# A change to a kernel

A Trainium2 kernel in raw Bass. Each change is traced through the code before it is run; then its result is given, and at the end why.

## The inputs

From the reference program:

~~~python
D_MODEL = 1024
BATCH = 1
SEQ = 256
DEPTH = 2
N_MIXERS = 2
N_RET = (DEPTH + 1) // 2
N_LRU = DEPTH // 2
RET_HEADS = D_MODEL // 256
RET_DK = 256
RET_DV = 2 * RET_DK
RET_QK_W = RET_HEADS * RET_DK
RET_V_W = RET_HEADS * RET_DV
RET_CHUNK = 128
ROPE_BASE = 10000.0
LRU_WIDTH = 1536
LRU_BLOCK = 256
LRU_BLOCKS = LRU_WIDTH // LRU_BLOCK
LRU_CONV = 4
LRU_C = 8.0
D_FF = ((8 * D_MODEL // 3 + 255) // 256) * 256
NORM_EPS = 1e-6
DEPTH_2 = 1
GRID_W = 64
CTX_LEN = 256
D_SSD = D_MODEL
SSD_HEADDIM = 64
SSD_HEADS = D_SSD // SSD_HEADDIM
SSD_GROUPS = 4
SSD_HEADS_PER_GROUP = SSD_HEADS // SSD_GROUPS
SSD_STATE = 128
CONV_W = 5
CHUNK = 128
CONV_DIM = D_SSD + 2 * SSD_GROUPS * SSD_STATE
D_FOURIER = D_MODEL // 2
FOURIER_GROUPS = 4
FOURIER_CH = D_FOURIER // FOURIER_GROUPS
D_MIX = D_SSD + D_FOURIER
D_PROJ = D_SSD + CONV_DIM + 2 * SSD_HEADS + D_FOURIER
N_EXPERT_GROUPS = 4
EXPERTS_PER_GROUP = 8
N_EXPERTS = N_EXPERT_GROUPS * EXPERTS_PER_GROUP
TOP_K_INNER = 2
def setup_inputs(seed=0):
    out = dict(first_inputs(seed))
    for name, value in second_inputs(seed + 1).items():
        if name != "x":
            out[name + "_2"] = value
    return out
def setup_inputs(seed=0):
    import zlib
    import numpy as np
    out = dict(_drawn_inputs(seed))
    spreads = {}
    factors = {'lru_gate_b': 14.461,
     'ctx_2': 4.232,
     'norm1_2': 2.885,
     'conv_b_2': 8.0,
     'd_skip_2': 200.0,
     'ssd_norm_2': 3.546,
     'b_rg_2': 21.957,
     'b_re_2': 18.345,
     'norm2_2': 3.251}
    for name, (base, spread) in spreads.items():
        noise = np.random.default_rng([zlib.crc32(name.encode()), seed]).standard_normal(out[name].shape)
        drawn = base * np.exp(spread * noise) if base else spread * noise
        out[name] = jnp.asarray(drawn.astype(out[name].dtype))
    for name, factor in factors.items():
        out[name] = (out[name] * factor).astype(out[name].dtype)
    return out
~~~

## The kernel

This version passes the check below. Parts that the changes do not touch are left out, as marked.

~~~python
from contextlib import ExitStack
import numpy as np
import concourse.bass as bass
from concourse import mybir
F32 = mybir.dt.float32
F32R = mybir.dt.float32r
I32 = mybir.dt.int32
ALU = mybir.AluOpType
ACT = mybir.ActivationFunctionType
AX_X = mybir.AxisListType.X
P = 128
T = 256
# ... lines 13 to 30 left out
NE = NG * NJ
# ... lines 32 to 35 left out
BPC = 8
CHUNK = BPC * P
SPLIT = 3
RING = 6
# ... lines 40 to 64 left out
SLOT = [u % DENSE_SLOTS for u in range(DENSE)]
TURN = [SLOT[:u].count(SLOT[u]) for u in range(DENSE)]
DENSE_USES = [SLOT.count(i) for i in range(RING)]
# ... lines 68 to 82 left out
EXPERT_UNITS = 3 * NE
BODY = 24
# ... lines 85 to 119 left out
for _m in range(KX):
    _seq.append(("ssd_xs", _m))
    _seq.append(("turn_b", _m) if _m < TURN_LAG else ("turn", _m - TURN_LAG))
for _m in range(KB // 2):
    _seq.append(("ssd_b", _m))
    _seq.append(("turn", KX - TURN_LAG + _m))
# ... lines 126 to 155 left out
def two_blocks(nc, a, out):
    ctx = ExitStack()
    with ctx:
        def sb(name, shape, dt=F32):
            x = ctx.enter_context(nc.sbuf_tensor(name, shape, dt))
            base[name] = nc.sbuf_base - 4 * int(np.prod(shape[1:]))
# ... lines 162 to 168 left out
        ring = [sb(f"ring{s}", [P, UNIT]) for s in range(RING)]
# ... lines 170 to 283 left out
        slot_full = [sem(f"slot_full{i}") for i in range(RING)]
        x_in = [sem(f"x_in{j}") for j in range(4)]
        first_in = [sem(f"first_in{j}") for j in range(4)]
        slot_used = [sem(f"slot_used{i}") for i in range(RING)]
        bank_full = [sem(f"bank_full{i}") for i in range(ROT)]
        bank_read = [sem(f"bank_read{i}") for i in range(ROT)]
        s = {n: sem(n) for n in (
            "ld_vec", "rtok_full", "rtok_ready", "g_ready", "gate_hi", "gate_lo",  "ld_glob", "ld_ret", "ld_ssd", "ld_ctx", "ld_wdt", "ld_wfour", "ld_route", "four_hi_ready", "y_hi_ready", "y_lo_ready", "dev_ready", "rtk_ready", "bias_ready",
            "ones_set", "csil_zero", "csil_ready", "w_hi_ready", "w_lo_ready", "chunk_used", "in_hi_ready", "in_lo_ready",
            "sq_ready", "osq_ready", "osum_ready", "sum_ready", "silu_ready", "hid_ready", "gy_ready", "pool_ready", "pool_step", "stats_full", "rstd_ready", "scaled_ready", "h_ready", "x_ready", "rope_done",
            "on_ready", "omv_ready", "osd_ready", "pads_zero", "uc_ready", "tap_ready", "lsp_dve", "lsp_act", "a_ready",
            "th_ready", "lsq_arg", "lsq_ready", "g_done", "go_hi_ready", "go_ready", "mod_full", "wt_ready", "ctx_sum", "ctx_full", "ctx_dev", "ctx_rstd", "ctx_v", "ctx_w", "ctx_hi_ready", "ctx_lo_ready", "coef_ready", "wdt_hi_ready", "wdt_lo_ready", "center_ready", "x_mod",
            "dt_dve", "dt_act", "dt_ready", "xw_ready", "xd_ready", "rl_ready", "cl_ready", "ce_ready", "dec_ready",
            "m_ready", "y_ready", "exp_arg", "exp_ready", "msk_ready", "count_full", "route_ready", "moe_init",
            "eq_ready", "sel_ready", "gath_full", "xg_ready", "sc_full", "sc_free", "gu_full", "gs_ready",
            "hs_ready", "ht_full", "ht_ready", "y_full", "yp_ready", "ylo_ready", "thi_ready", "gcol_ready", "out_done", "held_in", "dve_step", "act_step")}
        def bank(t):
            return ps[:, t % ROT, :]
        def await_room(pe, t):
            if t >= ROT:
                pe.wait_ge(bank_read[t % ROT], t // ROT)
        def await_full(eng, t):
            eng.wait_ge(bank_full[t % ROT], t // ROT + 1)
        def await_read(eng, t):
            eng.wait_ge(bank_read[t % ROT], t // ROT + 1)
        def chunks_by(name, j):
            first, count = CHUNK_AT[name]
            if name == "ret_v":
                return first + 4 * (j + 1) + 2
            if name == "ret_out" or name.startswith("ffn_out"):
                return min(first + -(-2 * (j + 1) * (KV if name == "ret_out" else KF) // BPC) + 2, CHUNK_AT["mix_out"][0])
            if name in OUTER and j < 4:
                return first + 10 + j // 2
            upto = first + 2 * (j + 1) + 2
            return min(upto, first + count) if name == "lru_y" else upto
        def await_unit(eng, u):
            if u:
                eng.wait_ge(slot_full[SLOT[u]], 16 * (TURN[u] + (SLOT[u] != 0)))
            else:
                for j in range(4):
                    eng.wait_ge(first_in[j], 16)
        OUTPUTS = ("ret_out", "ffn_out0", "lru_out", "ffn_out1")
        NORMS = [("ret", 0), ("x", 0), ("ffn", 0), ("x", 1), ("lru", 0), ("x", 2), ("ffn", 1), ("x", 3), ("v", 0), ("h", 0),
                 ("h", 1)]
        def await_norm(eng, n):
            kind, i = NORMS[n]
            if kind == "ffn":
                await_read(eng, TILE[f"ffn_in{i}", KF - 1])
            elif kind == "ret":
                eng.wait_ge(s["rope_done"], 2 * HEADS)
            elif kind == "lru":
                eng.wait_ge(s["pool_ready"], KL)
            elif kind == "v":
                eng.wait_ge(s["scaled_ready"], KD)
            else:
                eng.wait_ge(s["h_ready"] if kind == "h" else s["x_ready"], KD * (i + 1))
        block = ctx.enter_context(nc.Block())
        @block.sync
        def _(sp):
            sp.dma_start(vec[:, :], a["vec"]).then_inc(s["ld_vec"], 16)
            for j, piece in enumerate(("x", "w", "x", "w", "x", "x", "w", "w")):
                if piece == "x":
                    n = (0, None, 1, None, 2, 3)[j]
                    sp.dma_start(X[:, 2 * n:2 * n + 2, :], a["x"][:, 2 * n:2 * n + 2, :]).then_inc(x_in[n], 16)
                else:
                    n = (None, 0, None, 1, None, None, 2, 3)[j]
                    part = slice(n * CHUNK, (n + 1) * CHUNK)
                    sp.dma_start(ring[0][:, part], a["dense"][0][:, part]).then_inc(first_in[n], 16)
            for u in range(1, DENSE):
                if TURN[u]:
                    sp.wait_ge(slot_used[SLOT[u]], TURN[u])
                if u == DENSE - 1:
                    await_full(sp, TILE["state", SG_ - 1])
                sp.dma_start(ring[SLOT[u]][:, :], a["dense"][u]).then_inc(slot_full[SLOT[u]], 16)
            def load_expert(n, unit):
                i = EXPERT_SLOT[n]
                sp.dma_start(ring[i][:, :], a["experts"][bass.ds(unit, 1)].rearrange("u p n -> (u p) n")).then_inc(
                    slot_full[i], 16)
            def expert_rest(done):
                def turn(b, first):
                    for n in range(first, RING):
# ... lines 365 to 379 stand in the diff
                else:
                    if EXPERT_SLOT[n] == FOUR_SLOT:
                        sp.wait_ge(s["chunk_used"], MIX0 + FG)
                    sp.wait_ge(slot_used[EXPERT_SLOT[n]], DENSE_USES[EXPERT_SLOT[n]])
                load_expert(n, n)
            expert_rest(0)
            sp.wait_ge(s["route_ready"], 1)
            n_rounds = sp.value_load(rounds[0:1, 0:1], min_val=1, max_val=T // CAP)
            with sp.If(n_rounds > 1):
                with sp.Fori(1, n_rounds) as r:
                    for n in range(RING):
                        early = 1 if n == RING - 1 else 0
                        sp.wait_ge(slot_used[EXPERT_SLOT[n]], r * (EXPERT_UNITS // RING) + (DENSE_USES[EXPERT_SLOT[n]] + early))
                        load_expert(n, n)
                    expert_rest(r * (EXPERT_UNITS // RING))
            for j in range(4):
                sp.wait_ge(s["h_ready"], KD + 2 * j + 2)
                sp.dma_start(out[:, 2 * j:2 * j + 2, :], H[:, 2 * j:2 * j + 2, :]).then_inc(s["out_done"], 16)
            sp.wait_ge(s["out_done"], 64)
        @block.gpsimd
        def _(pool):
            steps = [0]
            def settle(x):
                x.then_inc(s["pool_step"], 1)
                steps[0] += 1
                pool.wait_ge(s["pool_step"], steps[0])
            def sum_squares(i):
                for j in range(1, 4):
                    pool.wait_ge(s["sq_ready"], 4 * i + j + 1)
                    settle(pool.tensor_tensor(out=sq2[:, 0:2, :], in0=sq2[:, 0:2, :], in1=sq2[:, 2 * j:2 * j + 2, :],
                                              op=ALU.add))
                pool.tensor_tensor(out=sq2[:, 0, :], in0=sq2[:, 0, :], in1=sq2[:, 1, :], op=ALU.add).then_inc(
                    s["sum_ready"], 1)
            rstd2 = rstd[:, :].unsqueeze(1).to_broadcast([P, 2, T])
            sum_squares(0)
            await_unit(pool, 2)
            pool.dma_start(cst[:, :], a["ret_cst"]).then_inc(s["ld_ret"], 16)
            pool.dma_start(iota[:, :], a["glob"][:, 0:CAP]).then_inc(s["ld_glob"], 16)
            pool.dma_start(ident[:, :], a["glob"][:, CAP:CAP + P]).then_inc(s["ld_glob"], 16)
            pool.dma_start(upper[:, :], a["glob"][:, CAP + P:CAP + 2 * P]).then_inc(s["ld_glob"], 16)
            pool.dma_start(wdt[:, :, :], a["wdt"]).then_inc(s["ld_wdt"], 16)
            sum_squares(1)
            pool.dma_start(cx, a["ctx"]).then_inc(s["ld_ctx"], 16)
            sum_squares(2)
            pool.wait_ge(s["rstd_ready"], 5)
            for j in range(KL):
                await_read(pool, TILE["lru_u", j] if j < KL // 2 else TILE["lru_y", j - KL // 2])
                v = upad[:, 2 * j:2 * j + 2, LPAD:] if j < KL // 2 else gy[:, 2 * j - KL:2 * j - KL + 2, :]
                pool.tensor_tensor(out=v, in0=v, in1=rstd2, op=ALU.mult).then_inc(s["pool_ready"], 1)
            sum_squares(3)
            pool.wait_ge(s["ld_ctx"], 16)
            settle(pool.tensor_tensor(out=sqc, in0=cx, in1=cx, op=ALU.mult))
            settle(pool.tensor_tensor(out=sqc[:, 0:4, :], in0=sqc[:, 0:4, :], in1=sqc[:, 4:8, :], op=ALU.add))
            settle(pool.tensor_tensor(out=sqc[:, 0:2, :], in0=sqc[:, 0:2, :], in1=sqc[:, 2:4, :], op=ALU.add))
            pool.tensor_tensor(out=sqc[:, 0, :], in0=sqc[:, 0, :], in1=sqc[:, 1, :], op=ALU.add).then_inc(s["ctx_sum"], 1)
            pool.wait_ge(s["ctx_rstd"], 1)
            for j in range(4):
                c2 = cx[:, 2 * j:2 * j + 2, :]
                pool.tensor_tensor(out=c2, in0=c2, in1=lnb.unsqueeze(1).to_broadcast([P, 2, T]), op=ALU.mult).then_inc(s["ctx_v"], 1)
            for j in range(4):
                pool.wait_ge(s["ctx_hi_ready"], 2 * j + 2)
                pool.tensor_tensor(out=ctx_lo[:, 2 * j:2 * j + 2, :], in0=cx[:, 2 * j:2 * j + 2, :],
                                   in1=ctx_hi[:, 2 * j:2 * j + 2, :].bitcast(F32), op=ALU.subtract).then_inc(s["ctx_lo_ready"], 1)
            sum_squares(4)
            pool.wait_ge(s["mod_full"], 12)
            pool.dma_start(wr[0], a["wroute"][:, 0:4, :]).then_inc(s["ld_route"], 16)
            pool.dma_start(wfour, a["wfour"].rearrange("p (a b) n -> p a (b n)", a=2)).then_inc(s["ld_wfour"], 16)
            await_full(pool, TILE["ssd_xs", KX - 1])
            pool.dma_start(cst[:, 0:2048], a["ssd_cst"]).then_inc(s["ld_ssd"], 16)
            pool.dma_start(wr[1], a["wroute"][:, 4:8, :]).then_inc(s["ld_route"], 16)
            await_full(pool, TILE["ssd_z", 3])
            for h in range(SH):
                await_read(pool, TILE["row", h])
                if h >= 4:
                    await_full(pool, TILE["y", h // 2 - 2])
                cg = c_lat[:, h // 4:h // 4 + 1, :].to_broadcast([P, 2, T])
                pool.tensor_tensor(out=cut(ce_at[h % 4], 2, T), in0=cut(act2[:, h % 2, :], 2, T), in1=cg, op=ALU.mult).then_inc(
                    s["ce_ready"], 1)
            for j in (1, 2):
                pool.wait_ge(s["sq_ready"], 4 * 6 + j + 1)
# ... lines 460 to 462 left out
        def _(pe):
# ... lines 464 to 745 left out
            def turn(m):
                pe.wait_ge(s["wt_ready"], KB // 2 + m + 1)
                t = TILE["turn", m]
                await_room(pe, t)
                x = xs_both(m)
                turned(t, [x[:, n, tau * P:(tau + 1) * P] for n in range(2) for tau in range(2)])
# ... lines 752 to 760 left out
            for m in range(KX):
# ... lines 762 to 766 left out
                else:
                    turn(m - TURN_LAG)
            for j in range(KB // 2):
                split_gemm("ssd_b", 2 * j + 2, KD, in_hi, in_lo, first_m=2 * j, unit=lambda name, i: release("ssd_xs", 1))
                turn(KX - TURN_LAG + j)
# ... lines 772 to 781 left out
            def dft_tokens(g):
# ... lines 783 to 785 left out
                for n, (tau, part, tab) in enumerate(((0, 0, clx), (1, 0, clx), (0, 1, slx), (1, 1, slx))):
                    lo = tau * 256 + part * P
# ... lines 788 to 849 left out
            for kind, i in head_order():
# ... lines 851 to 865 left out
                else:
# ... lines 867 to 874 left out
                    for part in range(6):
                        for h in (2 * i, 2 * i + 1):
# ... lines 877 to 879 left out
                            x, cols, y = (
# ... lines 881 to 885 left out
                                (state_of[:, 256 + lo:256 + lo + SP_], slice(0, T), ce_at[h % 4][:, T:2 * T]))[part]
                            mm(bank(t)[rows, cols], x, y, part == 0, part == 5,
                               bank_full[t % ROT] if part == 5 and h % 2 else None)
# ... lines 889 to 910 left out
                    y_sums(3)
                n = MIX0 + b // BPC
                if b % BPC == 0:
                    chunk_begin(n)
                wh, wl = (w[:, b % BPC * P:(b % BPC + 1) * P] for w in (part_hi(n), part_lo(n)))
                if c >= KX:
                    xh, xl = four_hi[:, c - KX, :], four_lo[:, c - KX, :]
                    await_read(pe, TILE["dft", 3 * (c - KX) + 2])
                else:
                    xh, xl = y_hi[:, c, :], y_lo[:, c, :]
                    pe.wait_ge(s["y_lo_ready"], c + 1)
                last = c == KX - 1 and m % 2 == 1
                o = bank(t)[:, m % 2 * T:(m % 2 + 1) * T]
                mm(o, wh, xh, c == KX and m % 2 == 0, False)
                mm(o, wh, xl, False, False)
                mm(o, wl, xh, False, last, bank_full[t % ROT] if last else None)
                if last and m > 1:
                    logits(m // 2 - 1)
            chunk_end()
            left.append(slot_used[SLOT[DENSE - 1]])
            logits(3)
            pe.wait_ge(s["sum_ready"], 6)
            pe.wait_ge(s["sq_ready"], 4 * 7)
            for tau in range(2):
                for n, c in enumerate((0, KD - 2, KD - 1)):
                    mm(ps[:, STAT, T + tau:T + tau + 1], SQ[:, c, tau * P:(tau + 1) * P], ones[:, 0:1], n == 0, n == 2,
                       s["rtok_full"] if tau == 1 and n == 2 else None)
            for half in range(2):
                for tau in range(2):
                    tt = TILE["t_tok", 2 * half + tau]
                    await_room(pe, tt)
                    turned(tt, [X[:, 4 * half + c, tau * P:(tau + 1) * P] for c in range(4)])
            t = TILE["route", 1]
            await_room(pe, t)
            pe.wait_ge(s["msk_ready"], 1)
            mm(bank(t)[:, 0:NE], upper[:, :], msk[:, 0, :], True, True)
            mm(bank(t)[:, NE:2 * NE], ones[:, :], msk[:, 0, :], True, False)
            mm(bank(t)[:, NE:2 * NE], upper[:, :], msk[:, 1, :], False, True, bank_full[t % ROT])
            pe.wait_ge(s["dev_ready"], 1)
            mm(ps[:, STAT, T:T + NE], ones[:, :], msk[:, 0, :], True, False)
            mm(ps[:, STAT, T:T + NE], ones[:, :], msk[:, 1, :], False, True, s["count_full"])
            def held_rows(i):
                if i < 5:
                    return cst[:, i * FE:(i + 1) * FE]
                return act2[:, i - 5, :] if i < 7 else lr2[:, :, :].rearrange("p a b -> p (a b)")
            def keep_busy(bk, n):
                for _ in range(2 * n):
                    pe.matmul(ps[:, bk, 0:P], ones[:, :], ones[:, :], start=True, stop=True)
            def scatter(use0, n0, par, end=False):
                for part in range(4):
                    if end and part % 2 == 0:
                        pe.wait_ge(s["ylo_ready"], n_rounds * NE + part // 2)
                        pe.wait_ge(s["yp_ready"], n_rounds * NE + part // 2)
                    if end and part > 1:
                        pe.wait_ge(s["x_ready"], KD * 4 + 2 * (part - 1))
                    else:
                        pe.wait_ge(s["sc_free"], use0 + (n0 + max(part, 1) + 1))
                    for m in range(2):
                        c = 2 * part + m
                        o = ps[:, 6 + (n0 + part) % 2, m * T:(m + 1) * T]
                        mm(o, yp_hi[:, c * P:(c + 1) * P], SGt[:, par, :], True, False)
                        i = mm(o, yp_lo[:, c * P:(c + 1) * P], SGt[:, par, :], False, True)
                    i.then_inc(s["sc_full"], 1)
            def gather(tp, half, first):
                for c in range(4 * half, 4 * half + 4):
                    o = ps[:, first + c % 4 // 2, c % 2 * T:(c % 2 + 1) * T]
                    for tau in range(2):
                        for n, x in enumerate((t_hi, t_lo)):
                            i = mm(o, x[:, tau, c * P:(c + 1) * P], S2[:, tp, tau, :], tau + n == 0, tau + n == 2)
                    if c % 2:
                        i.then_inc(s["gath_full"], 1)
            await_read(pe, TILE["route", 0])
            await_read(pe, TILE["route", 1])
            for half in range(2):
                for tau in range(2):
                    await_read(pe, TILE["t_tok", 2 * half + tau])
                if half == 0:
                    pe.wait_ge(s["eq_ready"], 1)
                gather(0, half, GATHER0[half])
            pe.wait_ge(s["route_ready"], 1)
# ... lines 991 to 997 stand in the diff
                        def await_half(j):
# ... lines 999 to 1005 stand in the diff
                        release_half(5)
                        for up in range(2):
                            if up:
                                pe.wait_ge(s["yp_ready"], pair * 2 + 1)
# ... lines 1010 to 1016 stand in the diff
                                    w = await_half(2 * up + c // 4)
                                    if c:
                                        release_half(2 * up)
                                if par == 0 and up == 0:
                                    pe.wait_ge(s["xg_ready"], turns * 16 + (8 * tp + c + 1))
                                for e in range(2):
                                    lo = par * P + e * CAP
                                    mm(ps[e * CAP:(e + 1) * CAP, up, :], xg[:, tp, c, lo:lo + CAP],
                                       held_rows(4 * e + c) if held else
                                       w[:, (4 * e + c % 4) * FE:(4 * e + c % 4 + 1) * FE], c == 0, c == KD - 1,
                                       s["gu_full"] if e == 1 and c == KD - 1 else None)
                            release_half(2 * up + 1)
                        pe.wait_ge(s["sc_free"], turns * 20 + (5 * n + 5))
                        for tau in range(2):
                            i = pe.transpose(ps[:, 6 + (5 * n + 4) % 2, tau * P:(tau + 1) * P],
                                             SGb[:, tp, tau, par * P:(par + 1) * P], ident[:, :])
                        i.then_inc(s["sc_full"], 1)
                        pe.wait_ge(s["sel_ready"], turns * 2 + (tp + 2))
                        gather(1 - tp, par, 2)
                        pe.wait_ge(s["hs_ready"], pair + 1)
                        for c in range(KE):
                            i = pe.transpose(ps[:, 0, c * P:(c + 1) * P], hs[:, c * P:(c + 1) * P], ident[:, :])
                        i.then_inc(s["ht_full"], 1)
                        pe.wait_ge(s["ht_ready"], pair + 1)
                        for c in range(KE):
                            if c % 2 == 0:
                                w = await_half(4 + c // 2)
                                if c:
                                    release_half(4)
                            for half in range(2):
                                for e in range(2):
                                    lo = (2 * e + c % 2) * D + half * 512
# ... lines 1049 to 1057 stand in the diff
            norm_sums(squares_of_input(7), 0)
        @block.scalar
        def _(act):
            steps = [0]
            def fn(o, i, f, inc=None, **kw):
                x = act.activation(o, i, f, **kw)
                if inc is not None:
                    x.then_inc(inc, 1)
                return x
            def settle(x):
                x.then_inc(s["act_step"], 1)
                steps[0] += 1
                act.wait_ge(s["act_step"], steps[0])
            def read(t, o, f=ACT.Copy, cols=512, **kw):
                await_full(act, t)
                fn(o, bank(t)[:, 0:cols], f, bank_read[t % ROT], **kw)
            def pairs(v, j):
                return v[:, 2 * j:2 * j + 2, :].rearrange("p a b -> p (a b)")
            def squares(src, ready):
                for j in range(4):
                    ready(j)
                    fn(pairs(SQ, j), pairs(src, j), ACT.Square, s["sq_ready"])
            def inv_rms(n, bk=STAT):
                act.wait_ge(s["stats_full"], n + 1)
                if n:
                    await_norm(act, n - 1)
                settle(fn(lnb[:, :], ps[:, bk, 0:T], ACT.Ln, scale=1.0 / D, bias=col("eps")))
                fn(rstd[:, :], lnb[:, :], ACT.Exp, s["rstd_ready"], scale=-0.5)
            def mixer_last(name):
                t = TILE[name, 3]
                fn(pairs(M, 3), bank(t), ACT.Copy, bank_read[t % ROT])
            def next_input(i, name, units):
                first = CHUNK_AT[name][0]
                if i:
                    inv_rms(2 * i - 1)
                    mixer_last(OUTPUTS[i - 1])
                for j in range(4):
                    for c in (2 * j, 2 * j + 1):
                        if i:
                            act.wait_ge(s["x_ready"], KD * (i - 1) + c + 1)
                        else:
                            act.wait_ge(x_in[j], 16)
                        fn(in_hi[:, c, :], X[:, c, :], ACT.Identity, s["in_hi_ready"], scale=col("norm_g", 2 * i * KD + c))
                        if i == 0 and c == 2 * j and j < 3:
                            weights_hi(j + 1)
                    fn(pairs(sq2, j), pairs(X, j), ACT.Square, s["sq_ready"])
                    if i:
                        weights_hi(first + j + 3)
                for u in units:
                    mod_read(u)
                weights_hi(first + KD)
                inv_rms(2 * i)
            def mod_read(i):
                if i >= 2:
                    act.wait_ge(s["mod_full"], i - 1)
                read(TILE["mod", i], act2[:, i % 2, :])
            def mixer_out(name, before=None):
                for j in range(4):
                    t = TILE[name, j]
                    if before is not None:
                        before(j)
                    if j == 3:
                        fn(small[:, 500:501], col("eps"), ACT.Ln)
                    await_full(act, t)
                    fn(pairs(SQ, j), bank(t), ACT.Square, s["osq_ready"])
                    if j < 3:
                        fn(pairs(M, j), bank(t), ACT.Copy, bank_read[t % ROT])
            def x_after(i):
                return lambda j: act.wait_ge(s["x_ready"], KD * i + 2 * j + 2)
            chunk = [0]
            def weights_hi(upto):
                for n in range(chunk[0], upto):
                    u, lo = CHUNK_UNIT[n]
                    if u:
                        await_unit(act, u)
                    else:
                        act.wait_ge(first_in[n], 16)
                    if n >= SPLIT:
                        act.wait_ge(s["chunk_used"], set_free(n))
                    if n == MIX0:
# ... lines 1138 to 1172 left out
            def gate_hi(h):
                for tau in range(2):
                    await_read(act, TILE[f"t{h}", tau])
                    part = slice(tau * P, (tau + 1) * P)
                    fn(sg_hi[:, 4 * h:4 * h + 4, part], sg[:, 4 * h:4 * h + 4, part], ACT.Copy, s["gate_hi"])
# ... lines 1178 to 1302 left out
            def center_two(name, v, j, first):
                center(TILE[name, j], [v[:, 2 * j + n, :] for n in range(2)], [first + 2 * j + n for n in range(2)])
# ... lines 1305 to 1311 left out
            def turned_tile(m):
                t = TILE["turn", m]
# ... lines 1314 to 1474 left out
            def gathered(tp, half, first, count):
                for n in range(2):
                    act.wait_ge(s["gath_full"], count + (n + 1))
                    for m in range(2):
                        c = 4 * half + 2 * n + m
                        fn(xg[:, tp, c, :], ps[:, first + n, m * T:(m + 1) * T], ACT.Identity, s["xg_ready"],
# ... lines 1481 to 1485 left out
            with act.Fori(0, n_rounds) as r:
                with act.Fori(0, EXPERT_UNITS // BODY) as b:
                    turns = r * (EXPERT_UNITS // BODY) + b
                    for n in range(4):
                        pair, tp, par = turns * 4 + n, n // 2, n % 2
# ... lines 1491 to 1494 left out
                        gathered(1 - tp, par, 2, turns * 8 + (2 * n + 4))
# ... lines 1496 to 1503 left out
        def _(dve):
# ... lines 1505 to 1568 left out
            def next_input(i, name):
                first = CHUNK_AT[name][0]
# ... lines 1571 to 1576 left out
                for j in range(4):
# ... lines 1578 to 1586 left out
                    if j:
                        weights_lo(first + (0, 3, 5, KD)[j])
# ... lines 1589 to 1677 left out
            def modulation():
                settle(modulated(0, 5 * KD))
                for n, (part, which, gain) in enumerate(((4, 0, "norm2"), (1, 0, "norm1"), (1, 1, "norm1"))):
                    stt(coef[:, 2 - n, :], mod[:, part * KD:(part + 1) * KD, which], 1.0, col(gain, 0, KD), ADD, MUL,
# ... lines 1682 to 1710 left out
            first, count = CHUNK_AT["lru_u"][0], CHUNK_AT["lru_u"][1] + CHUNK_AT["lru_y"][1]
            for i in range(KL):
                weights_lo(first + min(count, 10 + (5 * i + 4) // 4))
# ... lines 1714 to 1779 left out
            def taps_two(name, v, j, first):
# ... lines 1781 to 1783 left out
                taps(t, [v[:, 2 * j + n, :] for n in range(2)], [bank(t)[:, n * T:(n + 1) * T] for n in range(2)],
                     [first + 2 * j + n for n in range(2)])
# ... lines 1786 to 1855 left out
            for m in range(KX):
                await_read(dve, TILE["turn", m])
# ... lines 1858 to 1994 left out
            def token_rest(j):
# ... lines 1996 to 1998 left out
                part = slice(half * 512, (half + 1) * 512)
                stt(t_lo[:, tau, part], bank(t), rstd_tok[:, tau:tau + 1], t_hi[:, tau, part].bitcast(F32), MUL, SUB,
# ... lines 2001 to 2014 left out
            def scatter_add(use0, n0, end=False):
                for part in range(4):
                    dve.wait_ge(s["sc_full"], use0 + (n0 + part + 1))
                    for m in range(2):
                        c = 2 * part + m
                        stt(X[:, c, :], ps[:, 6 + (n0 + part) % 2, m * T:(m + 1) * T], mod[:, 5 * KD + c, 0:1], X[:, c, :], MUL,
                            ADD, s["x_ready"] if end else s["sc_free"] if m else None)
# ... lines 2022 to 2066 left out
            with dve.Fori(0, n_rounds) as r:
                with dve.Fori(0, EXPERT_UNITS // BODY) as b:
                    turns = r * (EXPERT_UNITS // BODY) + b
                    for n in range(4):
                        pair, tp, par = turns * 4 + n, n // 2, n % 2
                        if par == 0:
                            select(b * 16 + 8 * tp + 8, 1 - tp, turns * 2 + (tp + 2))
                        scatter_add(turns * 20, 5 * n)
# ... lines 2075 to 2077 left out
                        dve.wait_ge(s["sc_full"], turns * 20 + (5 * n + 5))
# ... lines 2079 to 2081 left out
                        for half in range(2):
                            part = slice(half * 512, (half + 1) * 512)
                            dve.wait_ge(s["yp_ready"], pair * 2 + (2 + half))
                            stt(yp_lo[:, part], ps[:, 4 + half, :], gcol[:, par, :], yp_hi[:, part].bitcast(F32), MUL, SUB,
# ... lines 2086 to 2092 left out
def _units(x):
    n = -(-x.shape[1] // UNIT)
    if n * UNIT != x.shape[1]:
        x = np.concatenate([x, np.zeros((P, n * UNIT - x.shape[1]), x.dtype)], 1)
    return x.reshape(P, n, UNIT).transpose(1, 0, 2)
def _blocks(w, tiles=None):
    kt, mt = w.shape[0] // P, w.shape[1] // P
# ... lines 2100 to 2103 left out
def _outer_blocks(w, tiles=None):
    kt, mt = w.shape[0] // P, w.shape[1] // P
# ... lines 2106 to 2108 left out
    first = x[:, :BPC].transpose(0, 2, 1, 3)
    return _units(np.concatenate([first.reshape(P, -1), x[:, BPC:].reshape(P, -1)], 1))
def _mix_blocks(w):
    kt, mt = w.shape[0] // P, w.shape[1] // P
# ... lines 2113 to 2115 left out
def _third_blocks(w):
    kt, mt = w.shape[0] // P, w.shape[1] // P
    x = w.reshape(kt, P, mt, P).transpose(1, 0, 2, 3)
    return _units(np.concatenate([x[:, :8].reshape(P, -1), x[:, 8:].transpose(0, 2, 1, 3).reshape(P, -1)], 1))
def _rows(w):
    return w.reshape(-1, P, w.shape[1]).transpose(1, 0, 2)
def _cols(x):
    return np.moveaxis(x.reshape(*x.shape[:-1], -1, P), -1, 0).reshape(P, -1)
# ... lines 2124 to 2152 left out
def _layout(i):
# ... lines 2154 to 2182 left out
    dense = np.concatenate([parts[name][first:first + n] for name, first, n in STREAM])
    experts = []
    for e in range(0, NE, 2):
        for name in ("w_eg_2", "w_eu_2", "w_ed_2"):
            halves = [_rows(one[name][0, x]).reshape(P, 2, -1) for x in (e, e + 1)]
            experts.append(_units(np.stack(halves, 2).reshape(P, -1)))
# ... lines 2189 to 2216 left out
    return {
        "vec": vec, "x": _rows(one["x"][0].T), "ctx": _rows(one["ctx_2"][0].T), "dense": dense,
        "experts": np.concatenate(experts), "ret_cst": ret, "ssd_cst": ssd, "glob": glob,
        "wdt": _rows(wi[:, t0:f0]), "wfour": one["w_four_2"][0].transpose(1, 0, 2), "wroute": _rows(wroute),
    }
def kernel(**inputs):
# ... lines 2223 to 2226 left out
    dram = {n[3:]: nc.dram_tensor(n, x.shape, F32, kind="ExternalInput").ap() for n, x in arrays.items()}
# ... lines 2228 to 2231 left out
~~~

## The check

Each version is built for the chip and then run in the instruction-level simulator with its race detector on. The run must end, and the outputs must be finite and agree with the reference within bounds. A version can fail by a data race, a semaphore race, a deadlock, NaN or inf, wrong values, a read of memory that it has not written, or a refusal by the build. The simulator fills memory that was never written with NaN and refuses most reads of bytes that still belong to an earlier tile. The race detector takes semaphore waits and drains, with what follows from them, as order. Queue order serves between TensorE's matmuls and transposes, except in the row-tile case below; on another engine it does not order a compute instruction's write after an earlier compute instruction's read, whatever the distance. It also counts as data races, when nothing orders them, two engines on one PSUM bank and 32-partition quadrant, reads included; two matmuls from different row tiles of one tiling mode into one bank and quadrant; and two Pool instructions in which different Q7 cores both read or both write the same 16 partitions, the cores being counted from each operand's start partition. A wait on an engine's compute instruction covers its earlier compute instructions. Most reads of SBUF or PSUM bytes last written under another tensor's name are refused, padding included.

## Change 1, to the kernel above

~~~diff
--- before.py
+++ after.py
@@ -365,15 +365,15 @@
                         early = 2 if n == RING - 1 else 1
                         sp.wait_ge(slot_used[EXPERT_SLOT[n]], b + done + (DENSE_USES[EXPERT_SLOT[n]] + early))
                         load_expert(n, b * RING + n + RING)
-                with sp.Fori(0, EXPERT_UNITS // RING - 2) as b:
+                turn(0, 1)
+                with sp.Fori(1, EXPERT_UNITS // RING - 1) as b:
                     turn(b, 0)
-                turn(EXPERT_UNITS // RING - 2, 1)
             for n in range(RING):
                 if EXPERT_SLOT[n] == PART_SLOT:
                     sp.wait_ge(s["h_ready"], KD)
                     first = 0
                     for x in (flat_cst, act2[:, :, :].rearrange("p a b -> p (a b)"), lr2[:, :, :].rearrange("p a b -> p (a b)")):
-                        part = a["experts"][EXPERT_UNITS - RING][:, first:first + x.shape[1]]
+                        part = a["experts"][RING][:, first:first + x.shape[1]]
                         sp.dma_start(x, part).then_inc(s["held_in"], 16)
                         first += x.shape[1]
                     sp.wait_ge(s["chunk_used"], CHUNKS)
@@ -991,7 +991,7 @@
             pe.wait_ge(s["moe_init"], 1)
             n_rounds = pe.value_load(rounds[0:1, 0:1], min_val=1, max_val=T // CAP)
             with pe.Fori(0, n_rounds) as r:
-                def four_pairs(b, end):
+                def four_pairs(b, begin):
                     turns = r * (EXPERT_UNITS // BODY) + b
                     for n in range(4):
                         pair, tp, par = turns * 4 + n, n // 2, n % 2
@@ -999,7 +999,7 @@
                             i = EXPERT_SLOT[j]
                             of_round = EXPERT_UNITS // RING - (j == 0)
                             pe.wait_ge(slot_full[i], r * (16 * of_round) + b * (16 * BODY // RING)
-                                       + 16 * (DENSE_USES[i] - (i == 0) + n + 1))
+                                       + 16 * (DENSE_USES[i] - (i == 0) + n + 1 - (j == 0 and not (begin and n == 0))))
                             return ring[i]
                         def release_half(j):
                             left.append(slot_used[EXPERT_SLOT[j]])
@@ -1010,7 +1010,7 @@
                                 pe.wait_ge(s["ylo_ready"], pair * 2 + 1)
                                 scatter(turns * 20, 5 * n, 1 - par)
                             for c in range(KD):
-                                held = end and n == 3 and not up and c < 4
+                                held = begin and n == 1 and not up and c < 4
                                 if held and c == 0:
                                     pe.wait_ge(s["held_in"], 48)
                                 elif c % 4 == 0:
@@ -1049,9 +1049,9 @@
                                     mm(ps[e * CAP:(e + 1) * CAP, 4 + half, :], hT[:, c, e * CAP:(e + 1) * CAP],
                                        w[:, lo:lo + 512], c == 0, c == KE - 1,
                                        s["y_full"] if e == 1 and c == KE - 1 and half == 1 else None)
-                with pe.Fori(0, EXPERT_UNITS // BODY - 1) as b:
+                four_pairs(0, True)
+                with pe.Fori(1, EXPERT_UNITS // BODY) as b:
                     four_pairs(b, False)
-                four_pairs(EXPERT_UNITS // BODY - 1, True)
             keep_busy(1, 3)
             scatter(n_rounds * (5 * NE // 2), 0, 1, True)
             keep_busy(1, 3)
~~~

### Trace

1. Hunks in order.
   - Hunk 1a, sync engine, `expert_rest`: the peeled `turn(EXPERT_UNITS // RING - 2, 1)` after the loop becomes `turn(0, 1)` before it. The loop bounds become `Fori(1, EXPERT_UNITS // RING - 1)`. Touches `ring`, `slot_used`, `slot_full`.
   - Hunk 1b: the DMA into `flat_cst`, `act2`, `lr2` now takes expert unit `RING` instead of `EXPERT_UNITS - RING`. Semaphore `held_in`.
   - Hunk 2: the parameter `end` becomes `begin`.
   - Hunk 3: the `slot_full` threshold in `await_half` gains `- (j == 0 and not (begin and n == 0))`.
   - Hunk 4: `held` moves from n == 3 of the last body to n == 1 of the first.
   - Hunk 5: `four_pairs(0, True)` is peeled in front, with `Fori(1, EXPERT_UNITS // BODY)` after it.

2. Constants. `_layout` walks experts two at a time and cuts three arrays per pair into units. `held_rows` splits a unit into eight rows of FE: five from `cst`, two from `act2`, one from `lr2`. `await_half` is called with j = 0..5, so a pair takes six units. `EXPERT_UNITS = 3 * NE`, six per pair for NE/2 pairs, agrees. The printed group constants give 4 x 8 = 32 experts, so 96 units, 16 pairs and, with `BODY = 24`, four bodies of four pairs. Pair p owns units 6p..6p+5.

3. Is each unit loaded once, to the right slot? The initial loads put units 0..5 in slots `EXPERT_SLOT[0..5]`. `turn(b, first)` loads unit `b * RING + n + RING`. `turn(0, 1)` loads 7..11. `Fori(1, 15)` gives b = 1..14: b = 1 loads 12..17, b = 7 loads 48..53, b = 14 loads 90..95. The missing unit is 6, which is pair 1, j = 0. Hunk 1b fetches `a["experts"][RING]`, unit 6, and hunk 4 uses held data at body 0, n = 1, pair 1. These agree, and unit 90 now goes to the ring, where pair 15 reads it with `held` false.

4. Are the held rows in the right order? The unit layout stacks halves, then the two experts, then four rows of FE. The ring reads `w[:, (4 * e + c % 4) * FE: ...]`; held reads row `4 * e + c` with c < 4. These index the same columns. The fill loop advances `first` through flat `cst`, `act2`, `lr2`, matching i < 5, i < 7 and the last row. Only the source unit changed; the column slicing is as before.

5. Does `slot_full` for j = 0 count properly? The slot's expert loads in a round serve pairs 0, 2, 3, ..., 15: fifteen, matching `of_round = 16 - 1`. Leave out the dense base `DENSE_USES[i] - (i == 0)`.
   - Body 0, n = 0: the correction is 0, threshold 16. One load. Correct.
   - Body 0, n = 1: held, so `await_half(0)` is not called. At c = 4 `await_half(1)` runs, with j = 1 and no correction: 16 * 2, units 1 and 7. Correct.
   - Body 0, n = 2: 16 * (3 - 1) = 32, units 0 and 12. Correct.
   - Body 2, n = 1, pair 9: 128 + 16 * 1 = 144 = 16 * 9; loads for pairs 0, 2..9 are nine. Correct.
   - Body 3, n = 3, pair 15: 192 + 48 = 240, fifteen loads. Correct.
   - Round 1, pair 0: 240 + 16, the sixteenth load. Correct.
   A threshold too low would let stale weights through; one too high would hang. Neither occurs. `begin` is a Python literal and `n`, `j` are Python integers, so the subtraction is folded while the kernel is built.

6. Does `slot_used` still count when pair 1 reads nothing from slot `EXPERT_SLOT[0]`? At c = 4, `held` is false, so the branch `w = await_half(...)` and `if c: release_half(2 * up)` runs. Pair 1 therefore still releases j = 0, and the total is 16 per round. `turn(1, 0)` at n = 0 waits for `1 + done + DENSE_USES + 1`, that is pair 0's and pair 1's releases. Unit 12 then overwrites unit 0, whose last reads were in pair 0. The wait is later than needed, yet safe. For b = 14 it waits for base + 15, pair 14's release, before unit 90 replaces unit 84. Correct.

7. Could that later wait form a cycle? The sync queue is in order. `turn(0, 1)`: n = 1..4 wait for pair 0's releases. n = 5 has `early = 2`, and needs the second `release_half(5)`, appended at the start of pair 1. Its carrier is in lines left out, but the appending order in pair 1 is release 5, then the held matmuls, as it was in the old pair 15. Pair 1's held matmuls need `held_in` 48, not a ring load. They can run before unit 11 arrives. Then `await_half(1)` needs unit 7, queued before unit 11, and release 0 follows, which frees unit 12. PE next needs units 8, 9, 10, all queued before 11. Unit 11 needs only pair 1's beginning. No load waits for a consumer that waits for a later load.

8. Does `held_in` come in time? The held DMAs stand in the initial `for n in range(RING)` loop, before `expert_rest(0)`, and wait for `h_ready` at `KD`. PE waits for 48, three DMAs of 16 each. The DMA page of the Trainium skill says only the full increment means the data landed; 48 is the sum of all three, so every one has landed. The DMAs' place and gating in the queue are unchanged; only PE's read is earlier.

9. Can `cst`, `act2` or `lr2` be overwritten between load and read? The old version read them in pair 15 of every round, so the bytes already had to survive that whole span. The new reads, pair 1 of each round, lie inside it after the `held_in` wait. In round 1 the same unit 6 is wanted and the buffers still hold it. The span of required validity shrinks.

10. Later rounds. The sync loop waits for `r * 16 + DENSE_USES + early` with early 0 for n = 0..4: all sixteen releases, now including pair 15's real use of unit 90. In round 0, pair 15's release at c = 4 is appended after its c = 0..3 matmuls were issued; PSUM's page says matmuls complete in program order, so a later increment covers them. `expert_rest(r * 16)` then starts with `turn(0, 1)`, `0 + done + ...`, which has the old form with a smaller literal.

11. Trace-time state. `w` is evaluated only in the non-held arm of the conditional expression, and n = 0 has set `w` elsewhere. `left`: the last appended release in a pair is `release_half(4)` at c = 2 of the down product, with matmuls following, so the peeled body in front hands nothing special to the loop, just as the loop handed it to the peel before. The exact drain of `left` is in unprinted lines.

12. Other engines. Scalar and vector loops run `Fori(0, EXPERT_UNITS // BODY)` with `turns` and `pair`. PE's sequence is still body 0, 1, 2, 3, so `sc_free`, `xg_ready`, `gu_full`, `hs_ready` and the rest keep their counts. With b = 0, `turns = r * 4`. PSUM banks and matmul shapes are unchanged. Pair 1 has par = 1, so the `xg_ready` wait under `par == 0` is not its own; pair 0, with the same `tp`, waited for all eight blocks.

13. Weighing. Loads, the held unit, the full-counts and the used-counts all moved together. The riskiest new access is PE's read of unit 12 in pair 2, closed by the threshold of two expert loads in `await_half` and by pair 1's empty release that gates its DMA. No fault was found; the remaining doubt is in the unprinted `left` handling. The forecast is a pass.

Verdict before the run: it passes the check (chance of passing: 94 in 100).

### Result

The version passed the check. It also gave the right result on a Trainium2 chip.

## Why change 1 passed

A near version deadlocked:

~~~text
DeadlockException: Deadlock detected!
simulate(): machine quiescent with 8 timeline(s) still parked — deadlock:
  Core 0: PE waits for SP, SP waits for PE.
  The program has branches, so an instruction said to be still to come may never run.
  Core 0: PE is stuck at I-9026 (RegisterAlu, just before kernel.py:472): slot_full4 (Sem104) is 288 and must be >= 304. SP I-293 (DMACopy, kernel.py:360) adds 16 on each pass of its loop, and SP is stuck in that loop at I-13876; 2 more instructions would add to it.
[cut]
~~~

From that version to this one:

~~~diff
--- before.py
+++ after.py
@@ -998,5 +998,7 @@
                         def await_half(j):
                             i = EXPERT_SLOT[j]
-                            pe.wait_ge(slot_full[i], turns * (16 * BODY // RING) + 16 * (DENSE_USES[i] - (i == 0) + n + 1))
+                            of_round = EXPERT_UNITS // RING - (j == 0)
+                            pe.wait_ge(slot_full[i], r * (16 * of_round) + b * (16 * BODY // RING)
+                                       + 16 * (DENSE_USES[i] - (i == 0) + n + 1 - (j == 0 and not (begin and n == 0))))
                             return ring[i]
                         def release_half(j):
~~~

The easiest place to break was the load count for `j == 0`. `turn(0, 1)` loads units 7 to 11 but not unit 6; pair 1 takes unit 6 from the held rows. So `EXPERT_SLOT[0]` receives 15 loads per round while its pairs number 16. Pair 2 may ask for only two expert loads, units 0 and 12. The term `- (j == 0 and not (begin and n == 0))` gives exactly that, and `of_round` carries 15 into later rounds.

The near version lacked both terms, so pair 2 asked for a third load, unit 18. `turn(2, 0)` waits for `2 + done + DENSE_USES + 1` uses before loading it, and the third use is pair 2's own release, which stands behind the wait. This is a cycle.

The message shows `slot_full4` at 288 with 304 required, one DMA of 16 short, with PE and SP waiting for each other. By the code this is pair 2 of the first round: only the `j == 0` thresholds differ between the two versions, and pair 2 is the first to ask for a load too many. The message does not name the pair or the wait at which SP stands, and `DENSE_USES` is computed from left-out lines; 16 dense uses would give 288 = 16 × (16 + 2). The deciding rule comes from the code: a wait may count only loads that can be issued without the waiter's own later release.

The trace in hindsight. The forecast was right. Step 5 decided it: it counted the loads of `EXPERT_SLOT[0]` with unit 6 missing, 16 for pair 0, 32 for pair 2, 144 for pair 9, 240 for pair 15, and the next load at 256; the near version's deadlock is what that count excludes. Steps 3, 6 and 7 closed the rest: units 7 to 11 and 12 to 95 loaded once, pair 1 still releasing the slot, no load waiting on a later one. Steps 7 and 11 leaned on the left-out code that attaches `left` to an instruction; the pass settles that doubt for this version. The chip's right result was observed as well.

To carry over. When a skipped ring load moves from the end of a loop to its start, recount the slot's cumulative full-threshold for every later consumer, and check that each threshold counts no load gated by that consumer's own release.
